# One trunk block: norm, three gated mixers, convolutional feed-forward, final norm

A Trainium2 kernel in Tile, and a series of changes to it. Each change is traced through the code, then its result is given.

The kernel streams packed weights by DMA from SP, splits each block into a high and a low F32R part (`prep_next`), and multiplies them on PE into PSUM tiles from `big` (three slots of two banks) and `sml` (two slots of one bank). A first loop over eight 128-token pieces scales `xp`, computes `rst` from `xr`, fills `vas` and writes `h_hi` and `h_lo`; inside it PE, Activation, DVE and Pool keep code order, and SP keeps code order throughout. Gated linear attention, a spatial gating unit and a gated convolution follow, are merged through sigmoid gates, and pass through `wo`, a second norm, a feed-forward part in four groups and a final norm. Most working tiles share tag `b` of `bpool` with 25 slots; most weights use `raw`, `whi` and `wlo` of `wpool`. Semaphores follow from the tile accesses, and a slot passes on only after all accesses to its earlier tile.

## The inputs

The reference program's inputs, by name, type and shape:

~~~text
x: float32 [1, 1024, 1024]
norm_mix: float32 [1, 1024]
w_in: float32 [1, 1024, 7184]
gla_w_alpha: float32 [1, 16, 256]
gla_b_alpha: float32 [1, 256]
gla_norm: float32 [1, 512]
gla_w_out: float32 [1, 512, 1024]
sgu_ln_g: float32 [1, 512]
sgu_ln_b: float32 [1, 512]
sgu_ws: float32 [1, 4, 128, 128]
sgu_bs: float32 [1, 4, 128]
sgu_w_out: float32 [1, 512, 1024]
conv_w: float32 [1, 3, 512]
conv_w_out: float32 [1, 512, 1024]
w_o: float32 [1, 1024, 1024]
norm_ffn: float32 [1, 1024]
ffn_w_up: float32 [1, 1024, 5632]
ffn_conv_w: float32 [1, 3, 5632]
ffn_conv_b: float32 [1, 5632]
ffn_w_down: float32 [1, 2816, 1024]
norm_final: float32 [1024]
~~~

## The kernel

This version passes the check below.

~~~python
from contextlib import ExitStack
import numpy as np
import concourse.bass as bass
import concourse.tile as tile
from concourse import mybir
from concourse._compat import with_exitstack
from concourse.masks import make_identity
F32 = mybir.dt.float32
F32R = mybir.dt.float32r
I32 = mybir.dt.int32
AF = mybir.ActivationFunctionType
ALU = mybir.AluOpType
P = 128
T = 1024
D = 1024
NK = D // P
NT = T // P
HALF = 512
D_FF = 2816
NF = D_FF // P
EPS = 1e-6
GROUPS = (6, 6, 6, 4)
C_Q, C_K, C_V, C_GO, C_AL, C_SU, C_SV, C_CB, C_CC, C_CX, C_GT = (
    0, 256, 512, 1024, 1536, 1552, 2064, 2576, 3088, 3600, 4112)
V_NM, V_NF, V_BA, V_GN, V_CW, V_FW, V_FB, V_N = 0, 8, 16, 18, 22, 34, 166, 210
def plan():
    names = ["wv0", "wv1", "wv2", "wv3"]
    names += ["cc0", "cx0", "cb0", "q0", "k0", "cc1", "cx1", "cb1", "q1", "k1",
              "cc2", "cx2", "cb2", "cc3", "cx3", "cb3"]
    def merge(b):
        r = []
        for dt in range(NK):
            r.append(f"gt{b}{dt}")
            if dt % 2 == 0:
                r.append(f"y{b}{dt}")
        return r
    names += merge(2) + [f"go{h}" for h in range(4)] + merge(0)
    names += ["sv0", "sv1", "sv2", "sv3"] + [f"su{h}" for h in range(4)] + merge(1)
    names += [f"wo{dt}" for dt in range(NK)]
    f0 = 0
    ups = []
    for gi, g in enumerate(GROUPS):
        ups.append([(f"fg{f}", f"fu{f}") for f in range(f0, f0 + g)])
        f0 += g
    for gi, g in enumerate(GROUPS):
        for f, pair in enumerate(ups[gi]):
            if gi == 0 or f > 0:
                names += list(pair)
        if gi + 1 < len(GROUPS):
            names += list(ups[gi + 1][0])
            names += [f"dn{gi}{dt}" for dt in range(NK)]
        else:
            names += [f"dr{f}" for f in range(f0 - g, f0)]
    return names
def width(name):
    if name.startswith("wv"):
        return 2 * 528
    if name.startswith("dn"):
        return GROUPS[int(name[2])] * P
    return 1024
def host_layout(inp):
    w_in = inp["w_in"][0]
    w_up = inp["ffn_w_up"][0]
    w_dn = inp["ffn_w_down"][0]
    outs = (inp["gla_w_out"][0], inp["sgu_w_out"][0], inp["conv_w_out"][0])
    cols = {"q": C_Q, "k": C_K, "go": C_GO, "su": C_SU, "cb": C_CB, "cc": C_CC, "cx": C_CX}
    def kt(w):
        n, c = w.shape
        return w.reshape(n // P, P, c).transpose(1, 0, 2).reshape(-1)
    starts = np.cumsum((0,) + GROUPS)
    parts = []
    for name in plan():
        if name[:2] == "wv":
            r = slice(256 * int(name[2]), 256 * int(name[2]) + 256)
            parts.append(kt(np.concatenate([w_in[r, C_AL:C_AL + 16], w_in[r, C_V:C_V + 512]], axis=1)))
        elif name[:2] == "sv":
            r = slice(256 * int(name[2]), 256 * int(name[2]) + 256)
            parts.append(kt(w_in[r, C_SV:C_SV + 512]))
        elif name[:2] == "gt":
            c = C_GT + int(name[2]) * D + int(name[3]) * P
            parts.append(kt(w_in[:, c:c + P]))
        elif name[:2] == "wo":
            c = int(name[2]) * P
            parts.append(kt(inp["w_o"][0][:, c:c + P]))
        elif name[:2] in ("fg", "fu"):
            c = int(name[2:]) * P + (D_FF if name[1] == "u" else 0)
            parts.append(kt(w_up[:, c:c + P]))
        elif name[:2] == "dn":
            g, c = int(name[2]), int(name[3]) * P
            parts.append(kt(w_dn[starts[g] * P:starts[g + 1] * P, c:c + P]))
        elif name[:2] == "dr":
            f = int(name[2:])
            parts.append(w_dn[f * P:f * P + P].reshape(-1))
        elif name[0] == "y":
            w = outs[int(name[1])]
            c = int(name[2]) * P
            parts.append(np.stack([w[:, c:c + P], w[:, c + P:c + 2 * P]])
                         .reshape(2, 4, P, P).transpose(2, 0, 1, 3).reshape(-1))
        else:
            h = int(name[-1])
            c = cols[name[:-1]] + h * P
            parts.append(kt(w_in[:, c:c + P]))
    wst = np.concatenate(parts)
    def pv(v):
        return v.reshape(-1, P).T
    fw, cw = inp["ffn_conv_w"][0], inp["conv_w"][0]
    vec = np.concatenate(
        [pv(inp["norm_mix"][0]), pv(inp["norm_ffn"][0]), pv(inp["gla_b_alpha"][0]), pv(inp["gla_norm"][0])]
        + [pv(cw[i]) for i in range(3)] + [pv(fw[i]) for i in range(3)] + [pv(inp["ffn_conv_b"][0])], axis=1)
    xt = inp["x"][0].reshape(NT, P, NK, P).transpose(0, 3, 2, 1)
    wst_t = inp["sgu_ws"][0].transpose(2, 0, 1)
    rows = np.concatenate([inp["sgu_ln_g"][0], inp["sgu_ln_b"][0], inp["sgu_bs"][0].reshape(-1), inp["norm_final"]])
    arr = {"wst": wst, "vec": vec, "xt": xt, "x": inp["x"][0], "ws": wst_t, "wal": inp["gla_w_alpha"][0], "rows": rows}
    return {k: np.ascontiguousarray(v) for k, v in arr.items()}
@with_exitstack
def trunk_kernel(ctx: ExitStack, tc: tile.TileContext, wst, vec, xt, x, ws, wal, rows, out):
    nc = tc.nc
    const = ctx.enter_context(tc.tile_pool(name="const", bufs=1))
    sm = ctx.enter_context(tc.tile_pool(name="sm", bufs=2))
    hpool = ctx.enter_context(tc.tile_pool(name="hpool", bufs=1))
    wpool = ctx.enter_context(tc.tile_pool(name="wpool", bufs=3))
    bpool = ctx.enter_context(tc.tile_pool(name="bpool", bufs=25))
    big = ctx.enter_context(tc.tile_pool(name="big", bufs=3, space=bass.MemoryType.PSUM))
    sml = ctx.enter_context(tc.tile_pool(name="sml", bufs=2, space=bass.MemoryType.PSUM))
    ctx.enter_context(tc.manual_schedule(engines={mybir.EngineType.SP}))
    def B(shape=(P, T), dt=F32, name="b"):
        return bpool.tile(list(shape), dt, name=name, tag="b")
    def PS():
        return big.tile([P, T], F32, name="ps", tag="ps")
    def PSS():
        return sml.tile([P, HALF], F32, name="pss", tag="pss")
    def f(ap):
        return ap.bitcast(F32)
    def mm(o, l, r, start, stop):
        nc.tensor.matmul(o, lhsT=l, rhs=r, start=start, stop=stop)
    names = plan()
    offs = {}
    o = 0
    for n in names:
        offs[n] = o
        o += P * width(n)
    shapes = {}
    ready = {}
    pos = [0]
    def prep_next():
        if pos[0] >= len(names):
            return
        n = names[pos[0]]
        pos[0] += 1
        w = width(n)
        raw = B((P, w), name="wbr") if n[:2] == "wv" else wpool.tile([P, w], F32, name="raw", tag="raw", bufs=2)
        nc.sync.dma_start(out=raw, in_=wst[offs[n]:offs[n] + P * w].rearrange("(p n) -> p n", p=P))
        if n[:2] in ("wv", "sv", "dr"):
            hi, lo = B((P, w), F32R, "wbh"), B((P, w), F32R, "wbl")
        else:
            hi = wpool.tile([P, w], F32R, name="whi", tag="whi")
            lo = wpool.tile([P, w], F32R, name="wlo", tag="wlo")
        nc.scalar.copy(hi, raw)
        eng = nc.vector if n in ("wv0", "wv2") else nc.gpsimd
        eng.tensor_tensor(lo, raw, f(hi), op=ALU.subtract)
        ready[n] = (hi, lo)
    def weights(n, ahead=2):
        i = names.index(n)
        while pos[0] < min(len(names), i + 1 + ahead):
            prep_next()
        return ready.pop(n)
    def kview(w, c=P):
        return tuple(t.rearrange("p (k c) -> p k c", c=c) for t in w)
    def dense(ps, w, mh, ml, halves=(0, 1), k0=0):
        hi, lo = w
        n = hi.shape[1]
        for k in range(n):
            for hf in halves:
                s = slice(hf * HALF, hf * HALF + HALF)
                mm(ps[:, s], hi[:, k], mh(k0 + k)[:, s], k == 0, False)
                mm(ps[:, s], hi[:, k], ml(k0 + k)[:, s], False, False)
                mm(ps[:, s], lo[:, k], mh(k0 + k)[:, s], False, k == n - 1)
    def split(t, eng=None):
        hi, lo = B(dt=F32R, name="hi"), B(dt=F32R, name="lo")
        nc.scalar.copy(hi, t)
        (eng or nc.vector).tensor_tensor(lo, t, f(hi), op=ALU.subtract)
        return hi, lo
    vecs = const.tile([P, V_N], F32, name="vecs")
    nc.sync.dma_start(out=vecs, in_=vec)
    eps = const.tile([P, 1], F32, name="eps")
    nc.vector.memset(eps, EPS)
    warm = const.tile([P, 1], F32, name="warm")
    nc.scalar.activation(warm, eps, AF.Sqrt)
    xps, xrows = [], []
    def load_x(c):
        xp = wpool.tile([P, NK, P], F32, name="xp", tag="wlo" if c % 2 else "whi")
        if c == 0:
            nc.sync.dma_start(out=xp[:, 0:4], in_=xt[c, :, 0:4])
            nc.sync.dma_start(out=xp[:, 4:8], in_=xt[c, :, 4:8])
        else:
            nc.sync.dma_start(out=xp, in_=xt[c])
        xps.append(xp)
    def load_rows(c):
        xr = wpool.tile([P, D], F32, name="xr", tag="raw", bufs=2)
        nc.sync.dma_start(out=xr, in_=x[c * P:c * P + P])
        xrows.append(xr)
    load_x(0)
    ident = const.tile([P, P], F32, name="ident")
    make_identity(nc, ident)
    ones = const.tile([P, P], F32, name="ones")
    nc.vector.memset(ones, 1.0)
    walpha = const.tile([16, 256], F32, name="walpha")
    mask = const.tile([P, P], F32, name="mask")
    nc.gpsimd.memset(mask, 1.0)
    nc.gpsimd.affine_select(mask, mask, pattern=[[1, P]], compare_op=ALU.is_ge, fill=0.0, base=0,
                            channel_multiplier=-1)
    nc.gpsimd.memset(mask[0:64, 64:128], 0.0)
    dec = const.tile([P, 2, 16], F32, name="dec")
    def col(i):
        return vecs[:, i:i + 1]
    h_hi = hpool.tile([P, NK, T], F32R, name="h_hi")
    h_lo = hpool.tile([P, NK, T], F32R, name="h_lo")
    rst = const.tile([P, NT], F32, name="rst")
    xhl = {}
    def scale_piece(c):
        xp = xps[c]
        eng = nc.vector if c < 2 else nc.gpsimd
        hi, lo = B((P, NK, P), F32R, "xgh"), B((P, NK, P), F32R, "xgl")
        parts = (slice(0, 4), slice(4, 8)) if c == 0 else (slice(0, 8),)
        for ks in parts:
            n = ks.stop - ks.start
            g = vecs[:, V_NM + ks.start:V_NM + ks.stop].unsqueeze(2).broadcast_to([P, n, P])
            eng.tensor_tensor(xp[:, ks], xp[:, ks], g, op=ALU.mult)
            nc.scalar.copy(hi[:, ks], xp[:, ks])
        for ks in parts:
            nc.vector.tensor_tensor(lo[:, ks], xp[:, ks], f(hi)[:, ks], op=ALU.subtract)
        xhl[c] = (xp, hi, lo)
    def rstd_of(rs, ps, n):
        nc.scalar.activation(rs, ps, AF.Sqrt, scale=1.0 / n, bias=eps)
        nc.vector.reciprocal(rs, rs)
    def spread(ps, j, r):
        mm(ps[:, j * P:j * P + P], r.broadcast_to([P, P]), ident, True, True)
    def rstd_piece(c):
        rs = rst[:, c:c + 1]
        nc.scalar.activation(xrows[c], xrows[c], AF.Square, accum_out=rs)
        rstd_of(rs, rs, D)
    def norm_piece(c):
        xg = xhl[c][0]
        cs = slice(c * P, c * P + P)
        ps = PSS()
        spread(ps, 0, rst[:, c:c + 1])
        nc.vector.tensor_tensor(xg, xg, ps[:, :P].unsqueeze(1).broadcast_to([P, NK, P]), op=ALU.mult)
        nc.scalar.copy(h_hi[:, :, cs], xg)
        nc.vector.tensor_tensor(h_lo[:, :, cs], xg, f(h_hi)[:, :, cs], op=ALU.subtract)
    def hh(k):
        return h_hi[:, k]
    def hl(k):
        return h_lo[:, k]
    vas = [B((P, 2, 528), name="va") for _ in range(4)]
    ET = mybir.EngineType
    ps = PSS()
    for _ in range(20):
        mm(ps[:, :P], ones, ones, True, True)
    with tc.manual_schedule(engines={ET.PE, ET.Activation, ET.DVE, ET.Pool}):
        scale_piece(0)
        wv = [kview(weights(f"wv{i}", 0), 528) for i in range(4)]
        load_rows(0)
        for c in range(1, NT):
            load_x(c)
            load_rows(c)
        nc.sync.dma_start(out=walpha, in_=wal)
        for c in range(NT):
            if c + 1 < NT:
                scale_piece(c + 1)
            rstd_piece(c)
            _, xh, xl = xhl[c]
            ps = PS()
            for i, (q, part) in enumerate(((0, 0), (1, 0), (0, 1), (2, 0), (1, 1), (3, 0), (2, 1), (3, 1))):
                w = wv[q][part]
                for k in (2 * q, 2 * q + 1):
                    for o0, i0, n in ((0, 0, 272), (HALF, 272, 256)):
                        r = w[:, k % 2, i0:i0 + n]
                        mm(ps[:, o0:o0 + n], xh[:, k], r, i == 0 and k == 0, i == 7 and k == 7)
                        if part == 0:
                            mm(ps[:, o0:o0 + n], xl[:, k], r, False, False)
            va = vas[c // 2]
            rs = rst[:, c:c + 1]
            nc.scalar.activation(va[:, c % 2, 0:272], ps[:, 0:272], AF.Copy, scale=rs)
            nc.scalar.activation(va[:, c % 2, 272:528], ps[:, HALF:HALF + 256], AF.Copy, scale=rs)
            if c == 1:
                norm_piece(0)
            if c > 0:
                norm_piece(c)
            if c == NT - 1:
                prep_next()
                prep_next()
    decays = {}
    def decay(p):
        ps = PS()
        for hf in range(2):
            s = slice(hf * HALF, hf * HALF + HALF)
            mm(ps[:, s], walpha[:, p * P:p * P + P], alrt[0:16, s], True, True)
        t1, t2 = B(name="t1"), B(name="t2")
        ba = col(V_BA + p)
        nc.scalar.activation(t2, ps, AF.Abs, bias=ba)
        nc.vector.tensor_scalar(t1, ps, ba, 0.0, op0=ALU.add, op1=ALU.min)
        nc.scalar.activation(t2, t2, AF.Exp, scale=-1.0)
        nc.scalar.activation(t2, t2, AF.Ln, bias=ones[:, 0:1])
        nc.vector.tensor_tensor(t1, t1, t2, op=ALU.subtract)
        reset = B(name="reset")
        nc.gpsimd.memset(reset, 1.0)
        nc.gpsimd.memset(reset.rearrange("p (n c) -> p n c", c=64)[:, :, 0:1], 0.0)
        b = B(name="cum")
        nc.vector.tensor_tensor_scan(b, reset, t1, 0.0, op0=ALU.mult, op1=ALU.add)
        b3 = b.rearrange("p (n c) -> p n c", c=64)
        ee = B(name="ee")
        nc.gpsimd.tensor_tensor(ee.rearrange("p (n c) -> p n c", c=64),
                                b3[:, :, 63:64].broadcast_to([P, 16, 64]), b3, op=ALU.subtract)
        nc.scalar.activation(dec[:, p], b3[:, :, 63], AF.Exp, scale=1.0 / 16.0)
        e1, e2 = B(name="e1"), B(name="e2")
        nc.scalar.activation(e1, b, AF.Exp, scale=1.0 / 16.0)
        nc.scalar.activation(e2, b, AF.Exp, scale=-1.0 / 16.0)
        nc.scalar.activation(ee, ee, AF.Exp, scale=1.0 / 16.0)
        decays[p] = (e1, e2, ee)
    qk = {}
    def qk_pair(p):
        e1, e2, ee = decays[p]
        w = kview(weights(f"q{p}"))
        ps = PS()
        dense(ps, w, hh, hl)
        nc.vector.scalar_tensor_tensor(e1, ps, 0.125, e1, op0=ALU.mult, op1=ALU.mult)
        w = kview(weights(f"k{p}"))
        ps = PS()
        dense(ps, w, hh, hl)
        nc.vector.tensor_tensor(e2, ps, e2, op=ALU.mult)
        nc.vector.tensor_tensor(ee, ps, ee, op=ALU.mult)
        qk[p] = (e1, e2, ee)
    ots = [None] * 4
    carry = {}
    def gla_unit(p, hf):
        q_t, k_t, k_e = qk[p]
        tk = [slice((hf * 4 + j) * P, (hf * 4 + j) * P + P) for j in range(4)]
        ps = PSS()
        for j in range(4):
            nc.tensor.transpose(out=ps[:, j * P:j * P + P], in_=k_e[:, tk[j]], identity=ident)
        kp = B((P, 4, P), name="kp")
        nc.scalar.copy(kp, ps.rearrange("p (j c) -> p j c", c=P))
        cps = [PSS(), PSS()]
        for j in range(4):
            c = hf * 4 + j
            va = vas[c // 2]
            for r in range(2):
                if c == 7 and r == 1:
                    continue
                rs = slice(r * 64, r * 64 + 64)
                for e in range(2):
                    h = p * 2 + e
                    mm(cps[r][e * 64:e * 64 + 64, j * P:j * P + P], kp[rs, j, e * 64:e * 64 + 64],
                       va[rs, c % 2, 16 + h * P:16 + h * P + P], True, True)
        st = carry.get(p)
        if st is None:
            st = B((P, 8, P), name="st")
        nx = B((P, 8, P), name="st") if hf == 0 else None
        for n in range(8):
            g = hf * 8 + n
            if g == 15:
                continue
            cs_ = cps[n % 2][:, (n // 2) * P:(n // 2) * P + P]
            dst = st[:, n + 1] if n < 7 else nx[:, 0]
            if g == 0:
                nc.vector.tensor_copy(dst, cs_)
            else:
                nc.vector.scalar_tensor_tensor(dst, st[:, n], dec[:, p, g:g + 1], cs_, op0=ALU.mult, op1=ALU.add)
        carry[p] = nx
        sps = [PSS(), PSS()]
        for j in range(4):
            for e in range(2):
                es = slice(e * 64, e * 64 + 64)
                mm(sps[e][:, j * P:j * P + P], k_t[es, tk[j]], q_t[es, tk[j]], True, True)
        scs = []
        for e in range(2):
            sc = B((P, 4, P), name="sc")
            nc.gpsimd.memset(sc, 0.0)
            nc.vector.copy_predicated(sc, mask.bitcast(I32).unsqueeze(1).broadcast_to([P, 4, P]),
                                      sps[e].rearrange("p (j c) -> p j c", c=P))
            scs.append(sc)
        for e in range(2):
            h = p * 2 + e
            es = slice(e * 64, e * 64 + 64)
            ps = PSS()
            for j in range(4):
                c = hf * 4 + j
                va = vas[c // 2]
                mm(ps[:, j * P:j * P + P], va[:, c % 2, 16 + h * P:16 + h * P + P], scs[e][:, j], True, False)
                for r in range(2):
                    if c == 0 and r == 0:
                        continue
                    n = 2 * j + r
                    mm(ps[:, n * 64:n * 64 + 64], st[es, n], q_t[es, c * P + r * 64:c * P + r * 64 + 64],
                       False, r == 1)
            if ots[h] is None:
                ots[h] = B(name="ot")
            nc.scalar.copy(ots[h][:, hf * HALF:hf * HALF + HALF], ps)
    yc = []
    cv = {}
    def conv_c(c):
        ps = PS()
        w = kview(weights(f"cc{c}"))
        dense(ps, w, hh, hl, halves=(0,))
        dense(ps, w, hh, hl, halves=(1,))
        cv[c] = B(name="cct")
        nc.scalar.copy(cv[c], ps)
    def conv_x(c):
        ps = PS()
        dense(ps, kview(weights(f"cx{c}")), hh, hl)
        z = B((P, T + 2), name="z")
        nc.gpsimd.memset(z[:, 0:2], 0.0)
        nc.vector.tensor_tensor(z[:, 2:T + 2], ps, cv[c], op=ALU.mult)
        y = B(name="y")
        nc.scalar.activation(y, z[:, 2:T + 2], AF.Identity, scale=col(V_CW + 8 + c))
        nc.vector.scalar_tensor_tensor(y, z[:, 1:T + 1], col(V_CW + 4 + c), y, op0=ALU.mult, op1=ALU.add)
        nc.vector.scalar_tensor_tensor(y, z[:, 0:T], col(V_CW + c), y, op0=ALU.mult, op1=ALU.add)
        cv[c] = y
    def conv_b(c):
        y = cv.pop(c)
        ps = PS()
        dense(ps, kview(weights(f"cb{c}")), hh, hl)
        nc.vector.tensor_tensor(y, ps, y, op=ALU.mult)
        yc.append(split(y))
    def conv(c):
        conv_c(c)
        conv_x(c)
        conv_b(c)
    conv_c(0)
    conv_x(0)
    alrt = B(name="alrt")
    for hf in range(2):
        ps = PSS()
        for j in range(4):
            c = hf * 4 + j
            nc.tensor.transpose(out=ps[0:16, j * P:j * P + P], in_=vas[c // 2][:, c % 2, 0:16], identity=ident)
        nc.scalar.copy(alrt[0:16, hf * HALF:hf * HALF + HALF], ps[0:16])
    decay(0)
    conv_b(0)
    qk_pair(0)
    gla_unit(0, 0)
    conv(1)
    gla_unit(0, 1)
    decay(1)
    qk_pair(1)
    gla_unit(1, 0)
    conv(2)
    gla_unit(1, 1)
    conv(3)
    ones_r = const.tile([P, P], F32R, name="ones_r")
    nc.vector.tensor_copy(ones_r, ones)
    def head_norm(h):
        sq = B(name="osq")
        nc.scalar.activation(sq, ots[h], AF.Square)
        hi, lo = split(sq)
        for hf in range(2):
            s = slice(hf * HALF, hf * HALF + HALF)
            ps = PSS()
            mm(ps, ones_r, hi[:, s], True, False)
            mm(ps, ones_r, lo[:, s], False, True)
            nc.scalar.activation(sq[:, s], ps, AF.Sqrt, scale=1.0 / P, bias=eps)
        nc.vector.reciprocal(sq, sq)
        nc.vector.scalar_tensor_tensor(ots[h], ots[h], col(V_GN + h), sq, op0=ALU.mult, op1=ALU.mult)
    for h in range(4):
        head_norm(h)
    merged = [None] * NK
    mhl = [None] * NK
    def merge(b, act):
        wy = None
        for dt in range(NK):
            ps = PS()
            dense(ps, kview(weights(f"gt{b}{dt}")), hh, hl)
            sg = B(name="sg")
            nc.scalar.activation(sg, ps, AF.Sigmoid)
            if dt % 2 == 0:
                wy = kview(weights(f"y{b}{dt}"))
            ps = PS()
            w = tuple(t[:, (dt % 2) * 4:(dt % 2) * 4 + 4] for t in wy)
            dense(ps, w, lambda k: act[k][0], lambda k: act[k][1])
            if b == 2:
                nc.vector.tensor_tensor(sg, ps, sg, op=ALU.mult)
                merged[dt] = sg
                continue
            nc.vector.tensor_tensor(sg, ps, sg, op=ALU.mult)
            m = merged[dt]
            if b == 0:
                nc.gpsimd.tensor_tensor(m, m, sg, op=ALU.add)
            else:
                nc.vector.tensor_tensor(m, m, sg, op=ALU.add)
                mhl[dt] = split(m)
    merge(2, yc)
    ya = []
    for h in range(4):
        ps = PS()
        dense(ps, kview(weights(f"go{h}")), hh, hl)
        sg = B(name="sgo")
        nc.scalar.activation(sg, ps, AF.Sigmoid)
        nc.vector.tensor_tensor(sg, ps, sg, op=ALU.mult)
        nc.vector.tensor_tensor(sg, sg, ots[h], op=ALU.mult)
        ya.append(split(sg))
    merge(0, ya)
    wsv = [kview(weights(f"sv{i}", 0), 512) for i in range(4)]
    lngb = B((P, 2, 512), name="lngb")
    nc.sync.dma_start(out=lngb.rearrange("p a c -> p (a c)"), in_=rows[0:1024].partition_broadcast(P))
    bst = B((P, 8, P), name="bst")
    nc.sync.dma_start(out=bst[:, 0:4].rearrange("p a c -> p (a c)"), in_=rows[1024:1536].partition_broadcast(P))
    nc.sync.dma_start(out=bst[:, 4:8], in_=ws)
    wsm = bst[:, 4:8]
    nc.gpsimd.affine_select(wsm, wsm, pattern=[[0, 4], [1, P]], compare_op=ALU.is_ge, fill=0.0, base=0,
                            channel_multiplier=-1)
    mvs = const.tile([P, NT, 2], F32, name="mvs")
    vns = [B((P, 2, 512), name="vn") for _ in range(4)]
    for c in range(NT):
        cs = slice(c * P, c * P + P)
        ps = PSS()
        for k in range(NK):
            hi, lo = wsv[k // 2]
            mm(ps, h_hi[:, k, cs], hi[:, k % 2], k == 0, False)
            mm(ps, h_hi[:, k, cs], lo[:, k % 2], False, False)
            mm(ps, h_lo[:, k, cs], hi[:, k % 2], False, k == NK - 1)
        vn = vns[c // 2][:, c % 2]
        nc.scalar.activation(vn, ps, AF.Gelu_apprx_tanh)
        st6 = sm.tile([P, 6], F32, name="st6")
        nc.vector.bn_stats(st6, vn)
        nc.vector.bn_aggr(mvs[:, c], st6)
    us = []
    for h in range(4):
        ps = PS()
        dense(ps, kview(weights(f"su{h}")), hh, hl)
        u = B(name="u")
        nc.scalar.activation(u, ps, AF.Gelu_apprx_tanh)
        us.append(u)
        if h == 0:
            rstd = const.tile([P, NT], F32, name="rstd")
            nc.scalar.activation(rstd, mvs[:, :, 1], AF.Sqrt, bias=eps)
            nc.vector.reciprocal(rstd, rstd)
            for c in range(NT):
                vn = vns[c // 2][:, c % 2]
                nc.vector.tensor_scalar(vn, vn, mvs[:, c, 0:1], rstd[:, c:c + 1], op0=ALU.subtract, op1=ALU.mult)
                nc.gpsimd.tensor_tensor(vn, vn, lngb[:, 0], op=ALU.mult)
                nc.gpsimd.tensor_tensor(vn, vn, lngb[:, 1], op=ALU.add)
    yb = []
    for h in range(4):
        ps = PS()
        for c in range(NT):
            mm(ps[:, c * P:c * P + P], vns[c // 2][:, c % 2, h * P:h * P + P], wsm[:, h], True, True)
        t = B(name="mx")
        nc.vector.tensor_tensor(t.rearrange("p (c t) -> p c t", t=P), ps.rearrange("p (c t) -> p c t", t=P),
                                bst[:, h].unsqueeze(1).broadcast_to([P, NT, P]), op=ALU.add)
        nc.vector.tensor_tensor(t, t, us[h], op=ALU.mult)
        yb.append(split(t))
    merge(1, yb)
    x2 = [None] * NK
    acc = B(name="acc")
    sums = [None, None]
    def wo_tile(dt, w, ps, halves):
        for hf in halves:
            dense(ps, w, lambda k: mhl[k][0], lambda k: mhl[k][1], halves=(hf,))
            s = slice(hf * HALF, hf * HALF + HALF)
            nc.vector.tensor_tensor(x2[dt][:, s], ps[:, s], x2[dt][:, s], op=ALU.add)
            if dt == 0:
                nc.scalar.activation(acc[:, s], x2[dt][:, s], AF.Square)
                continue
            sq = B((P, HALF), name="xsq")
            nc.scalar.activation(sq, x2[dt][:, s], AF.Square)
            eng = nc.gpsimd if dt < NK - 1 else nc.vector
            eng.tensor_tensor(acc[:, s], acc[:, s], sq, op=ALU.add)
            if dt == NK - 1:
                sums[hf] = PSS()
                for j in range(4):
                    mm(sums[hf][:, j * P:j * P + P], acc[:, hf * HALF + j * P:hf * HALF + j * P + P], ones, True, True)
    def load_x2(dt):
        x2[dt] = B(name="x2")
        nc.sync.dma_start(out=x2[dt].rearrange("p (c t) -> p c t", t=P), in_=xt[:, :, dt].rearrange("c p t -> p c t"))
    for dt in range(6):
        load_x2(dt)
        wo_tile(dt, kview(weights(f"wo{dt}")), PS(), (0, 1))
    load_x2(6)
    load_x2(7)
    w6, w7 = kview(weights("wo6")), kview(weights("wo7"))
    h_hi = hpool.tile([P, NK, T], F32R, name="h_hi")
    h_lo = hpool.tile([P, NK, T], F32R, name="h_lo")
    rst2 = const.tile([P, NT], F32, name="rst2")
    def norm_half(hf):
        s = slice(hf * HALF, hf * HALF + HALF)
        rs = rst2[:, hf * 4:hf * 4 + 4]
        rstd_of(rs, sums[hf].rearrange("p (j c) -> p j c", c=P)[:, :, 0], D)
        ps = PSS()
        for j in range(4):
            spread(ps, j, rst2[:, hf * 4 + j:hf * 4 + j + 1])
        for k in range(NK):
            t = B((P, HALF), name="h2")
            nc.vector.scalar_tensor_tensor(t, x2[k][:, s], col(V_NF + k), ps, op0=ALU.mult, op1=ALU.mult)
            nc.scalar.copy(h_hi[:, k, s], t)
            eng = nc.gpsimd if k % 2 else nc.vector
            eng.tensor_tensor(h_lo[:, k, s], t, f(h_hi)[:, k, s], op=ALU.subtract)
    p6, p7 = PS(), PS()
    wo_tile(6, w6, p6, (0,))
    wo_tile(7, w7, p7, (0,))
    wo_tile(6, w6, p6, (1,))
    norm_half(0)
    wo_tile(7, w7, p7, (1,))
    norm_half(1)
    def taps(ps, j):
        t = B(name="tap")
        nc.scalar.activation(t, ps, AF.Identity, scale=col(V_FW + 88 + j), bias=col(V_FB + j))
        nc.vector.scalar_tensor_tensor(t[:, 1:T], ps[:, 0:T - 1], col(V_FW + 44 + j), t[:, 1:T],
                                       op0=ALU.mult, op1=ALU.add)
        nc.vector.scalar_tensor_tensor(t[:, 2:T], ps[:, 0:T - 2], col(V_FW + j), t[:, 2:T],
                                       op0=ALU.mult, op1=ALU.add)
        return t
    act = {}
    def up_post(fi, pg, pu):
        tg = taps(pg, fi)
        nc.scalar.activation(tg, tg, AF.Silu)
        tu = taps(pu, NF + fi)
        nc.vector.tensor_tensor(tg, tg, tu, op=ALU.mult)
        act[fi] = split(tg)
    def up(fi):
        pg = PS()
        dense(pg, kview(weights(f"fg{fi}")), hh, hl)
        pu = PS()
        dense(pu, kview(weights(f"fu{fi}")), hh, hl)
        up_post(fi, pg, pu)
    wg0, wu0, wg1 = (kview(weights(n)) for n in ("fg0", "fu0", "fg1"))
    first = [PS(), PS(), PS()]
    for hf in range(2):
        for ps, w in zip(first, (wg0, wu0, wg1)):
            dense(ps, w, hh, hl, halves=(hf,))
    up_post(0, first[0], first[1])
    pu = PS()
    dense(pu, kview(weights("fu1")), hh, hl)
    up_post(1, first[2], pu)
    nfin = None
    f0 = 0
    for gi, g in enumerate(GROUPS):
        fs = list(range(f0, f0 + g))
        f0 += g
        for fi in fs:
            if fi not in act:
                up(fi)
        if gi + 1 < len(GROUPS):
            up(f0)
            for dt in range(NK):
                w = kview(weights(f"dn{gi}{dt}"))
                ps = PS()
                dense(ps, w, lambda k: act[fs[k]][0], lambda k: act[fs[k]][1])
                nc.vector.tensor_tensor(x2[dt], ps, x2[dt], op=ALU.add)
        else:
            wd = [weights(f"dr{fi}") for fi in fs]
            nfin = wpool.tile([P, D], F32, name="nfin", tag="wlo")
            nc.sync.dma_start(out=nfin, in_=rows[1536:2560].partition_broadcast(P))
            def tokens_major(c):
                ps = PS()
                for dt in range(NK):
                    nc.tensor.transpose(out=ps[:, dt * P:dt * P + P], in_=x2[dt][:, c * P:c * P + P], identity=ident)
                t = wpool.tile([P, D], F32, name="ot", tag="whi")
                nc.scalar.copy(t, ps)
                return t
            ot = tokens_major(0)
            for c in range(NT):
                cs = slice(c * P, c * P + P)
                ps = PS()
                fs_ = sm.tile([P, 4], F32, name="fss")
                sq = wpool.tile([P, D], F32, name="fsq", tag="raw", bufs=2)
                for hf in range(2):
                    s = slice(hf * HALF, hf * HALF + HALF)
                    for i, fi in enumerate(fs):
                        a, l = act[fi]
                        hi, lo = wd[i]
                        mm(ps[:, s], a[:, cs], hi[:, s], i == 0, False)
                        mm(ps[:, s], a[:, cs], lo[:, s], False, False)
                        mm(ps[:, s], l[:, cs], hi[:, s], False, i == g - 1)
                    nc.vector.tensor_tensor(ot[:, s], ps[:, s], ot[:, s], op=ALU.add)
                    nc.scalar.activation(sq[:, s], ot[:, s], AF.Square, accum_out=fs_[:, hf:hf + 1])
                    nc.vector.tensor_tensor(ot[:, s], ot[:, s], nfin[:, s], op=ALU.mult)
                nxt = tokens_major(c + 1) if c + 1 < NT else None
                nc.vector.tensor_tensor(fs_[:, 2:3], fs_[:, 0:1], fs_[:, 1:2], op=ALU.add)
                rstd_of(fs_[:, 2:3], fs_[:, 2:3], D)
                nc.scalar.activation(ot[:, 0:HALF], ot[:, 0:HALF], AF.Copy, scale=fs_[:, 2:3])
                nc.sync.dma_start(out=out[cs, 0:HALF], in_=ot[:, 0:HALF])
                nc.vector.tensor_scalar(ot[:, HALF:D], ot[:, HALF:D], fs_[:, 2:3], None, op0=ALU.mult)
                nc.sync.dma_start(out=out[cs, HALF:D], in_=ot[:, HALF:D])
                ot = nxt
_ORDER = ("wst", "vec", "xt", "x", "ws", "wal", "rows")
def kernel(**inputs):
    import concourse.bacc as _bacc
    import concourse.tile as _tile
    from concourse import mybir as _mybir
    from concourse.bass_utils import run_bass_kernel_spmd as _run
    laid = host_layout({k: np.asarray(v) for k, v in inputs.items()})
    nc = _bacc.Bacc("TRN2", target_bir_lowering=False, num_devices=1)
    arrays, args = {}, []
    for name in _ORDER:
        a = laid[name]
        arrays[f"in_{name}"] = a
        args.append(nc.dram_tensor(f"in_{name}", a.shape, _mybir.dt.from_np(a.dtype), kind="ExternalInput").ap())
    args.append(nc.dram_tensor("out_0", (T, D), _mybir.dt.float32, kind="ExternalOutput").ap())
    with _tile.TileContext(nc) as tc:
        trunk_kernel(tc, *args)
    r = _run(nc, [arrays], core_ids=[0])
    return r.results[0]["out_0"].reshape(1, T, D)
~~~

## The check

Each version is built for the chip and then run in the instruction-level simulator with its race detector on. The run must end, and the outputs must be finite and agree with the reference within bounds. A version can fail by a data race (a PSUM bank conflict among them), a semaphore race, a deadlock, NaN or inf, wrong values, a read of memory that it has not written, or a refusal by the build. The simulator fills memory that was never written with NaN and refuses most reads of bytes that still belong to an earlier tile. Tile gives a tile its slot at its first write; tiles of one tag take their slots in the order in which the code first writes them, while other ready work may be reordered; a deadlock over slots is found when the kernel is built.

## Change 1, to the kernel above

~~~diff
--- before.py
+++ after.py
@@ -196,7 +196,7 @@
             nc.sync.dma_start(out=xp, in_=xt[c])
         xps.append(xp)
     def load_rows(c):
-        xr = wpool.tile([P, D], F32, name="xr", tag="raw", bufs=2)
+        xr = B(name="xr")
         nc.sync.dma_start(out=xr, in_=x[c * P:c * P + P])
         xrows.append(xr)
     load_x(0)
@@ -239,6 +239,10 @@
         rs = rst[:, c:c + 1]
         nc.scalar.activation(xrows[c], xrows[c], AF.Square, accum_out=rs)
         rstd_of(rs, rs, D)
+    spreads = {}
+    def spread_piece(c):
+        spreads[c] = PSS()
+        spread(spreads[c], 0, rst[:, c:c + 1])
     def norm_piece(c):
         xg = xhl[c][0]
         cs = slice(c * P, c * P + P)
@@ -260,14 +264,16 @@
         scale_piece(0)
         wv = [kview(weights(f"wv{i}", 0), 528) for i in range(4)]
         load_rows(0)
-        for c in range(1, NT):
+        for c in (1, 2):
             load_x(c)
             load_rows(c)
         nc.sync.dma_start(out=walpha, in_=wal)
+        scale_piece(1)
+        rstd_piece(0)
         for c in range(NT):
-            if c + 1 < NT:
-                scale_piece(c + 1)
-            rstd_piece(c)
+            if c + 3 < NT:
+                load_x(c + 3)
+                load_rows(c + 3)
             _, xh, xl = xhl[c]
             ps = PS()
             for i, (q, part) in enumerate(((0, 0), (1, 0), (0, 1), (2, 0), (1, 1), (3, 0), (2, 1), (3, 1))):
@@ -278,16 +284,17 @@
                         mm(ps[:, o0:o0 + n], xh[:, k], r, i == 0 and k == 0, i == 7 and k == 7)
                         if part == 0:
                             mm(ps[:, o0:o0 + n], xl[:, k], r, False, False)
+            spread_piece(c)
+            if c + 2 < NT:
+                scale_piece(c + 2)
+            if c + 1 < NT:
+                rstd_piece(c + 1)
             va = vas[c // 2]
             rs = rst[:, c:c + 1]
             nc.scalar.activation(va[:, c % 2, 0:272], ps[:, 0:272], AF.Copy, scale=rs)
             nc.scalar.activation(va[:, c % 2, 272:528], ps[:, HALF:HALF + 256], AF.Copy, scale=rs)
-            if c == 1:
-                norm_piece(0)
-            if c > 0:
-                norm_piece(c)
-            if c == NT - 1:
-                prep_next()
+            norm_piece(c)
+            if c > 4:
                 prep_next()
     decays = {}
     def decay(p):
~~~

`load_rows` now takes `xr` from tag `b`, the piece loop loads three pieces ahead, a new `spread_piece` fills a `PSS()` tile, and the scaling, `norm_piece` and `prep_next` calls are reordered. Two things are to be checked: whether first writes under `b`, `whi` and `wlo` give each load a slot that earlier work frees, and whether `sml` has slots for both `spreads[c]` and the tile of `norm_piece`.

`load_x(c + 3)` at the top of iteration `c` asks for `whi` or `wlo`, three slots each. The same tag was given to pieces `c + 1`, `c - 1` and `c - 3`, and `norm_piece(c - 3)`, last reader of the oldest, stands three iterations above. Under `b`, eight `wbh` and `wbl`, six `xgh` and `xgl`, three `xr` and four `va` make 21 of 25, and even the four `wbr` fit beside them. The `xr` of piece `c + 3` precedes `xgh` of piece `c + 2`, and its DMA needs only releases above it.

`prep_next` follows `norm_piece(5)`, `norm_piece(6)` and `norm_piece(7)`. `raw` holds no `xr`, and `cb0` takes the slot that the subtraction for `cc0` frees. In `wlo`, `cc0` and `cx0` sit beside piece 7, whose slot passes to `cb0` after `norm_piece(7)`.

No line reads `spreads[c]`, so its `sml` slot is free once its matmul ends. `norm_piece(c)` takes the other slot, and its own multiply frees that one. Two slots suffice.

Verdict: it passes the check.

Result: the version passed the check.

## Change 2, on top of change 1

~~~diff
--- before.py
+++ after.py
@@ -246,8 +246,7 @@
     def norm_piece(c):
         xg = xhl[c][0]
         cs = slice(c * P, c * P + P)
-        ps = PSS()
-        spread(ps, 0, rst[:, c:c + 1])
+        ps = spreads.pop(c)
         nc.vector.tensor_tensor(xg, xg, ps[:, :P].unsqueeze(1).broadcast_to([P, NK, P]), op=ALU.mult)
         nc.scalar.copy(h_hi[:, :, cs], xg)
         nc.vector.tensor_tensor(h_lo[:, :, cs], xg, f(h_hi)[:, :, cs], op=ALU.subtract)
~~~

`norm_piece` now takes its PSUM tile from `spreads.pop(c)` instead of allocating one with `PSS()` and spreading `rst` into it. Two things are to be checked: whether `spread_piece(c)` reads `rst[:, c:c + 1]` only after `rstd_piece(c)` has finished it, and whether `spreads[c]` keeps its `sml` slot until the multiply in `norm_piece(c)` has read it.

`rstd_piece(0)` stands ahead of the piece loop, and `rstd_piece(c + 1)` stands in iteration `c`, below `spread_piece(c)`. Every `spread_piece(c)` therefore follows `rstd_piece(c)` in the code. Column `rst[:, c:c + 1]` is written three times there: by `accum_out=rs`, by the Sqrt and by `nc.vector.reciprocal(rs, rs)`. The matmul in `spread` reads that column, so it is ordered after the reciprocal.

`sml` has two slots. `spreads[c]` is written by one matmul and read by the multiply in `norm_piece(c)` of the same iteration, and its slot passes on only after both. `spread_piece(c + 1)` takes the other slot. `spread_piece(c + 2)` needs the first one again, and the multiply that frees it stands two iterations above.

Between that matmul and that multiply, DVE has the subtraction of `scale_piece(c + 2)` and the reciprocal of `rstd_piece(c + 1)`. Both use pieces whose loads are already written above, and neither needs later PE work, so the multiply is reached and the slot returns.

Verdict: it passes the check.

Result: the version passed the check.

## Change 3, on top of change 2

~~~diff
--- before.py
+++ after.py
@@ -292,8 +292,12 @@
             rs = rst[:, c:c + 1]
             nc.scalar.activation(va[:, c % 2, 0:272], ps[:, 0:272], AF.Copy, scale=rs)
             nc.scalar.activation(va[:, c % 2, 272:528], ps[:, HALF:HALF + 256], AF.Copy, scale=rs)
-            norm_piece(c)
-            if c > 4:
+            if c == 1:
+                norm_piece(0)
+            if c > 0:
+                norm_piece(c)
+            if c == NT - 1:
+                prep_next()
                 prep_next()
     decays = {}
     def decay(p):
~~~

`norm_piece(0)` moves to the iteration `c == 1`, just before `norm_piece(1)`, and the `prep_next` calls become two in the last iteration. Two things are to be checked: whether `sml` with two slots can hold `spreads[0]` and `spreads[1]` at once, and whether the tiles written by `prep_next` find slots under `raw`, `whi` and `wlo` that the `xp` tiles have released.

`spread_piece(0)` is written in iteration 0 and `spread_piece(1)` in iteration 1, ahead of both norm calls there. The warm-up `ps` has no reader and leaves `sml` after its twenty matmuls, so `spreads[0]` and `spreads[1]` fill exactly two slots. `norm_piece(0)` and `norm_piece(1)` then read both in iteration 1. The next writer, `spread_piece(2)`, stands in iteration 2 and needs the slot that `norm_piece(0)` has freed above it.

Keeping `xp` of piece 0 one iteration longer touches `whi`. `load_x(4)` in iteration 1 takes its third slot beside pieces 0 and 2; `load_x(6)` in iteration 3 takes the slot of piece 0, released in iteration 1.

Both `prep_next` calls stand after `norm_piece(7)`, the last reader of any `xp`. They prepare `cc0` and `cx0`: two `raw` slots, which no `xr` uses since `xr` is under `b`, and two of three slots in each of `whi` and `wlo`. Every slot needed is freed by code above its new writer.

Verdict: it passes the check.

Result: the version passed the check.

## Change 4, to the kernel above

~~~diff
--- before.py
+++ after.py
@@ -196,7 +196,7 @@
             nc.sync.dma_start(out=xp, in_=xt[c])
         xps.append(xp)
     def load_rows(c):
-        xr = wpool.tile([P, D], F32, name="xr", tag="raw", bufs=2)
+        xr = B(name="xr")
         nc.sync.dma_start(out=xr, in_=x[c * P:c * P + P])
         xrows.append(xr)
     load_x(0)
~~~

`load_rows` now allocates `xr` from `bpool` under tag `b` instead of from `wpool` under tag `raw`. Two things are to be checked: whether the first writes of all `xr` tiles can precede those of `xgh` and `xgl` from the loop, given the `whi` and `wlo` slots `load_x` needs on SP, and whether the 25 slots of `b` cover every tile live at once.

`load_rows(c)` for all eight pieces stands above the piece loop, so under `b` the code writes every `xr` before `xgh` of piece 1, which `scale_piece(1)` writes in iteration 0. Tiles of one tag are first written in code order, so that `xgh` must wait for `xr` of piece 7. SP also keeps code order: `xr` of pieces 6 and 7 come after `load_x(6)`. Tag `whi` has three slots, filled by `xp` of pieces 0, 2 and 4.

A slot returns only when `norm_piece(0)` has read `xp` of piece 0. It needs `rst` from `rstd_piece(0)`, whose Square stands on Activation behind the `nc.scalar.copy` of `scale_piece(1)`. Inside the block Activation keeps code order, and that copy is the first write of the waiting `xgh`.

The circle closes: `load_x(6)` waits for `norm_piece(0)`, that for the copy, the copy for `xr` of pieces 6 and 7, and those for `load_x(6)`. The count under `b` is no obstacle: two `xgh`/`xgl`, twelve weight tiles and eight `xr` make 22 of 25.

Verdict: it deadlocks.

Result: the version deadlocked.

~~~text
DeadlockException: Deadlock detected!
Tile xp_184 (needed by I-185, InstDMACopy from kernel.py::196) is waiting for a slot of tag 'whi' of pool 'wpool' (bufs=3); all of that tag's slots are held by xp_168, xp_176, xp_84.
If the tiles on a line above must be live at the same time, raise bufs= for their tag or give some of them another tag.
  line 699, in kernel: with _tile.TileContext(nc) as tc:
~~~

## Change 5, to the kernel above

~~~diff
--- before.py
+++ after.py
@@ -119,10 +119,10 @@
     sm = ctx.enter_context(tc.tile_pool(name="sm", bufs=2))
     hpool = ctx.enter_context(tc.tile_pool(name="hpool", bufs=1))
     wpool = ctx.enter_context(tc.tile_pool(name="wpool", bufs=3))
-    bpool = ctx.enter_context(tc.tile_pool(name="bpool", bufs=25))
+    bpool = ctx.enter_context(tc.tile_pool(name="bpool", bufs=24))
     big = ctx.enter_context(tc.tile_pool(name="big", bufs=3, space=bass.MemoryType.PSUM))
     sml = ctx.enter_context(tc.tile_pool(name="sml", bufs=2, space=bass.MemoryType.PSUM))
-    ctx.enter_context(tc.manual_schedule(engines={mybir.EngineType.SP}))
+    ctx.enter_context(tc.manual_schedule(engines={mybir.EngineType.SP, mybir.EngineType.PE}))
     def B(shape=(P, T), dt=F32, name="b"):
         return bpool.tile(list(shape), dt, name=name, tag="b")
     def PS():
@@ -166,6 +166,18 @@
         return ready.pop(n)
     def kview(w, c=P):
         return tuple(t.rearrange("p (k c) -> p k c", c=c) for t in w)
+    side = []
+    clock = [0]
+    def later(delay, step):
+        side.append((delay, step))
+    def tick():
+        clock[0] += 1
+        if side and clock[0] >= side[0][0]:
+            clock[0] = 0
+            side.pop(0)[1]()
+    def flush():
+        while side:
+            side.pop(0)[1]()
     def dense(ps, w, mh, ml, halves=(0, 1), k0=0):
         hi, lo = w
         n = hi.shape[1]
~~~

`bpool` goes from 25 to 24 buffers, the outer `manual_schedule` adds PE to SP, and the helpers `later`, `tick` and `flush` are defined without a caller. Two things are to be checked: whether at most 24 tiles of tag `b` must be live at any point, and whether PE in code order never waits on a slot or operand that only its own later instructions release.

When SP reaches `load_x2(7)`, sixteen `b` tiles hold the pairs in `mhl`, one holds `acc`, and seven hold `x2` of tiles 0 to 6. That is 24 of 24, and `x2[7]` is the 25th. `acc` is read until `sums[1]`, and the `x2` tiles are needed until `tokens_major` at the end, so only `mhl` could give a slot back. Its last readers are the matmuls of `wo_tile(7, w7, p7, (1,))`, which read all sixteen tiles.

PE now keeps code order. Ahead of those matmuls stand the four matmuls into `sums[0]` at the end of `wo_tile(7, w7, p7, (0,))`. They read `acc` after the Square of `x2[7]` has been added, so they need `x2[7]` loaded.

The circle closes: the load waits for an `mhl` slot, the slot for PE's later matmuls, these for `sums[0]`, and `sums[0]` for the load. The `xsq` of `wo_tile(6, w6, p6, (0,))` lacks a slot too, but its first write stands behind that of `x2[7]`. `later`, `tick` and `flush` have no caller.

Verdict: it deadlocks.

Result: the version deadlocked.

~~~text
DeadlockException: Deadlock detected!
Tile x2_5425 (needed by I-5426, InstDMACopy from kernel.py::586) is waiting for a slot of tag 'b' of pool 'bpool' (bufs=24); all of that tag's slots are held by acc_5036, hi_4398, hi_4486, hi_4580, hi_4668, hi_4762, hi_4850, hi_4944, hi_5032, lo_4399, lo_4487, lo_4581, lo_4669, lo_4763, lo_4851, lo_4945, lo_5033, x2_5037, x2_5098, x2_5163, x2_5228, x2_5293, x2_5358, x2_5423.
If the tiles on a line above must be live at the same time, raise bufs= for their tag or give some of them another tag.
  line 711, in kernel: with _tile.TileContext(nc) as tc:
~~~

## Change 6, on top of change 2

~~~diff
--- before.py
+++ after.py
@@ -263,7 +263,7 @@
         scale_piece(0)
         wv = [kview(weights(f"wv{i}", 0), 528) for i in range(4)]
         load_rows(0)
-        for c in (1, 2):
+        for c in range(1, NT):
             load_x(c)
             load_rows(c)
         nc.sync.dma_start(out=walpha, in_=wal)
~~~

The loop ahead of the pieces now calls `load_x` and `load_rows` for every `c` from 1 to `NT - 1`, while the calls for `c + 3` inside the piece loop stay. Two things are to be checked: whether SP can issue all those loads before any `norm_piece` releases an `xp` slot that they need, and whether the repeated loads leave `xps`, `xrows` and their slots consistent.

SP keeps code order, and the loop ahead of the pieces now writes `load_x(1)` to `load_x(7)`, each followed by its `load_rows`. `whi` has three slots; `xp` of pieces 0, 2 and 4 take them, so `load_x(6)` waits until `norm_piece(0)` releases piece 0. That multiply needs `spreads[0]`, hence `rst` from `rstd_piece(0)`.

On Activation `rstd_piece(0)` stands behind the copy in `scale_piece(1)`, and inside the block Activation keeps code order. The copy is the first write of `xgh` of piece 1 under `b`. First writes of a tag go in code order, so it waits for `xr` of pieces 6 and 7, whose DMAs stand behind `load_x(6)` on SP. The circle is closed.

The repeated calls append `xps` and `xrows` entries 8 to 12, while entries 0 to 7 keep their pieces. They bring a second fault: the repeated `load_x(3)` needs the `wlo` slot of the first piece 3, freed only by `norm_piece(3)`, while its `xr` precedes `xgh` of piece 2. SP meets `load_x(6)` before it.

Verdict: it deadlocks.

Result: the version deadlocked.

~~~text
DeadlockException: Deadlock detected!
Tile xp_184 (needed by I-185, InstDMACopy from kernel.py::196) is waiting for a slot of tag 'whi' of pool 'wpool' (bufs=3); all of that tag's slots are held by xp_168, xp_176, xp_84.
If the tiles on a line above must be live at the same time, raise bufs= for their tag or give some of them another tag.
  line 705, in kernel: with _tile.TileContext(nc) as tc:
~~~
